# A change to a kernel

A Trainium2 kernel in raw Bass. Each change is traced through the code before it is run; then its result is given, and at the end why.

## The inputs

From the reference program:

~~~python
D_MODEL = 1024
BATCH = 1
SEQ = 2048
DEPTH = 2
DEC_BATCH = 8
DEC_SEQ = 1
PAST_LEN = 16384
PAGE_SIZE = 128
N_EVEN = (DEPTH + 1) // 2
N_ODD = DEPTH // 2
RMS_EPS = 1e-6
NORM_EPS = 1e-5
RET_HEADS = 4
RET_DK = D_MODEL // RET_HEADS // 2
RET_DV = D_MODEL // RET_HEADS
RET_QK_WIDTH = RET_HEADS * RET_DK
RET_V_WIDTH = RET_HEADS * RET_DV
RET_CHUNK = 128
ROPE_BASE = 10000.0
S5_GROUP = 16
S5_WIDTH = D_MODEL
S5_GROUPS = S5_WIDTH // S5_GROUP
S5_STATE = 64
S5_DT_MIN = 1e-3
S5_DT_MAX = 1e-1
HG_HEAD_DIM = 128
HG_WIDTH = D_MODEL
HG_HEADS = HG_WIDTH // HG_HEAD_DIM
HG_CHUNK = 64
MIX0_WIDTH = RET_V_WIDTH + S5_WIDTH
IN0_WIDTH = 2 * RET_QK_WIDTH + 2 * RET_V_WIDTH + 2 * S5_WIDTH
SPLIT0 = (RET_QK_WIDTH, 2 * RET_QK_WIDTH, 2 * RET_QK_WIDTH + RET_V_WIDTH,
          2 * RET_QK_WIDTH + 2 * RET_V_WIDTH, 2 * RET_QK_WIDTH + 2 * RET_V_WIDTH + S5_WIDTH)
IN1_WIDTH = 4 * HG_WIDTH
kernel_name = "retnet_s5_hgrn2_hybrid_step"
~~~

The reference program's inputs, by name, type and shape:

~~~text
x_prompt: float32 [1, 2048, 1024]
x_sample: float32 [8, 1, 1024]
state_ret: float32 [1, 8, 4, 128, 256]
state_s5_re: float32 [1, 8, 64, 64]
state_s5_im: float32 [1, 8, 64, 64]
state_hgrn: float32 [1, 8, 8, 128, 128]
norm_w: float32 [2, 1024]
final_norm_w: float32 [1024]
w_in0: float32 [1, 1024, 5120]
ret_gn_w: float32 [1, 1024]
s5_lam_re: float32 [1, 64, 64]
s5_lam_im: float32 [1, 64, 64]
s5_log_dt: float32 [1, 64]
s5_b_re: float32 [1, 64, 64, 16]
s5_b_im: float32 [1, 64, 64, 16]
s5_c_re: float32 [1, 64, 16, 64]
s5_c_im: float32 [1, 64, 16, 64]
s5_d: float32 [1, 1024]
s5_glu_w: float32 [1, 1024, 1024]
s5_glu_b: float32 [1, 1024]
w_out0: float32 [1, 2048, 1024]
w_in1: float32 [1, 1024, 4096]
hg_lower_bounds: float32 [2, 1024]
hg_norm_w: float32 [1, 1024]
w_out1: float32 [1, 1024, 1024]
~~~

## The kernel

This version passes the check below. Parts that the changes do not touch are left out, as marked.

~~~python
from contextlib import ExitStack, contextmanager
import concourse.bass as bass
from concourse import mybir
F32 = mybir.dt.float32
F32R = mybir.dt.float32r
ACT = mybir.ActivationFunctionType
ALU = mybir.AluOpType
P = 128
D = 1024
KD = D // P
T = 2048
NT = T // P
NS = 8
# ... lines 14 to 16 left out
CREDIT = 16
# ... lines 18 to 20 left out
NPAIR = NG // 2
GC = 16
NP = 64
HALF = T // 2
NTH = NT // 2
CHH = HALF // L8
UCH = NS + 1 + CHH + 1 + NS
YCH = UCH - NS - 1
XC = CHH + 1
# ... lines 30 to 37 stand in the diff
    shape = list(ap.shape)
    shape[axis] = n
    return ap.broadcast_to(shape)
def pipelined(eng, front, back, count=NT):
    front(0, 0, 0)
    with eng.Fori(0, count // 2 - 1) as i:
        front(i * 2 + 1, i, 1)
        back(i * 2, i, 0)
        front(i * 2 + 2, i + 1, 0)
        back(i * 2 + 1, i, 1)
    front(count - 1, count // 2 - 1, 1)
    back(count - 2, count // 2 - 1, 0)
@contextmanager
def semaphores(nc, tag):
    made = []
    def sem(name):
        made.append(nc.alloc_semaphore(name=f"{tag}_{name}"))
        return made[-1]
# ... lines 56 to 66 stand in the diff
    else:
        with eng.Fori(0, n) as i:
            body(i)
def project_s5(nc, a, x_in, z, y_dram, out_p, out_s):
# ... lines 71 to 73 left out
    IN = NS + 1 + CHH
    STEPS = 17
    EV, BLKS = 4, 6
    with ExitStack() as ctx:
        def sb(name, shape, dt=F32):
# ... lines 79 to 86 left out
        w_raw = [sb(f"w_raw{i}", [P, KD, P]) for i in range(2)]
        w_hi = [sb(f"w_hi{i}", [P, KD, P], F32R) for i in range(2)]
        w_lo = [sb(f"w_lo{i}", [P, KD, P], F32R) for i in range(2)]
        xt = [sb(f"xt{i}", [P, D]) for i in range(2)]
        xn = [sb(f"xn{i}", [P, D]) for i in range(2)]
# ... lines 92 to 97 left out
        room = shared[:]
# ... lines 99 to 125 left out
        mag8, cos8, sin8 = (sb(n, [P, NPAIR]) for n in ("mag8", "cos8", "sin8"))
        turn_re, turn_im = sb("turn_re", [P, NPAIR, XC]), sb("turn_im", [P, NPAIR, XC])
# ... lines 128 to 136 left out
        gs = [in_x(UP, 2, P) for _ in range(2)]
        u = [in_x(2 * UP, UCH) for _ in range(2)]
        h_stack = in_x(UP, 2, YCH)
        y = [[in_x(2, YCH) for _ in range(UP)] for _ in range(2)]
        m_re, m_im, h_in, h_turned = (in_x(UP, 2, XC) for _ in range(4))
        ps = ctx.enter_context(nc.psum_tensor("p0_psum", [P, 8, BLK], F32))
        const_ld, s5_ld = sem("const_ld"), sem("s5_ld")
        x_ld, w_ld = [sem(f"x_ld{i}") for i in range(4)], [sem(f"w_ld{i}") for i in range(2)]
# ... lines 145 to 151 stand in the diff
         ev_done, zeroed, waited) = (sem(n) for n in (
             "sq_done", "rms_done", "rstd_done", "eps_set", "xn_done", "tp_done", "hi_done", "lo_done", "w_hi_done",
             "w_lo_done", "blk_done", "ev_done", "zeroed", "waited"))
        slot_ld = [sem(f"slot_ld{i}") for i in range(2)]
        wt_st, k_st, g_st = ([sem(f"{n}_st{i}") for i in range(2)] for n in ("wt", "k", "g"))
        y_st = [sem(f"y_st{i}") for i in range(2)]
        zero_st, kmat_st, out_st = sem("zero_st"), sem("kmat_st"), sem("out_st")
        (chain, dt_done, mag_done, red_done, sin_done, setup_done, prod_done, wg_done, w_done, wt_mm, wt_done,
         k_mm, k_done, g_done, x_mm, step_done, hs_done, y_mm, y_done) = (
             sem(n) for n in ("chain", "dt_done", "mag_done", "red_done", "sin_done", "setup_done", "prod_done",
                              "wg_done", "w_done", "wt_mm", "wt_done", "k_mm", "k_done", "g_done", "x_mm",
                              "step_done", "hs_done", "y_mm", "y_done"))
        def tiles_of(hf):
            return [(t, NTH * hf + t, P) for t in range(NTH)] + ([(NTH, NT, NS)] if hf == 0 else [])
# ... lines 166 to 181 left out
        def stores_before(hf, s):
            return CREDIT + sum(store_units(h, k) for h in range(2) for k in range(s % 2, N_P0, 2) if (h, k) < (hf, s))
        block = ctx.enter_context(nc.Block())
        @block.sync
# ... lines 186 to 193 stand in the diff
                    sp.wait_ge(xn_done, no - 3)
                sp.dma_start(x_of(no)[0:n, :], x_in["x"][tile, :, :] if n == P else x_in["s"])\
                    .then_inc(x_ld[slot_of(no)], 16)
            load_x(0, *tiles_of(0)[0])
            sp.dma_start(wrow[:], a["norm_w"][0].unsqueeze(0).broadcast_to([P, D])).then_inc(const_ld, 16)
            load_x(0, *tiles_of(0)[1])
            sp.dma_start(ident[:], a["ident"]).then_inc(const_ld, 16)
            for t in tiles_of(0)[2:4]:
                load_x(0, *t)
            for par in range(2):
                sp.dma_start(w_raw[par][:], a["w_in0"][par]).then_inc(w_ld[par], 16)
            for t in tiles_of(0)[4:7]:
                load_x(0, *t)
# ... lines 207 to 209 left out
            for c in range(2):
                for q in range(2):
                    sp.dma_start(s_stack[c * NP:(c + 1) * NP, :, q, :], a["s5_s0"][q * NP:(q + 1) * NP, c, :, :])\
# ... lines 213 to 218 stand in the diff
            def load_unit(half, n, i, par):
                def at(n, per):
                    return slice(n * per, (n + 1) * per) if isinstance(n, int) else bass.ds(n * per, per)
# ... lines 222 to 229 left out
            def strips(hf, s0, n, job):
                def two(i):
                    for par in range(2):
                        s = i * 2 + (s0 + par)
                        sp.wait_ge(w_lo_done, i * 2 + (hf * N_P0 + s0 + par + 1))
                        if not (isinstance(i, int) and s0 + 2 * i + 2 == N_P0):
                            sp.dma_start(w_raw[par][:], a["w_in0"][i * 2 + (s0 + par + 2)]).then_inc(w_ld[par], 16)
                        elif hf == 0:
                            sp.dma_start(w_raw[par][:], a["w_in0"][par]).then_inc(w_ld[par], 16)
# ... lines 239 to 243 left out
                        if job == "setup":
                            for e in range(2):
                                j = i * 4 + (2 * (s0 - SETUP_0) + 2 * par + e)
                                sp.wait_ge(k_done, i * 4 + (2 * (s0 - SETUP_0) + 2 * par + e + 3))
                                sp.dma_start(kpad[bass.ds(i * 8 + 2 * (2 * (s0 - SETUP_0) + 2 * par + e), 2), :, P:2 * P]
                                             .rearrange("g ch x -> (g ch) x"), kt[e][:]).then_inc(k_st[e], 16)
                                sp.wait_ge(g_done, i * 4 + (2 * (s0 - SETUP_0) + 2 * par + e + 1))
                                sp.dma_start(g_dram[j], g_stack[e].rearrange("p q t o -> p q (t o)"))\
                                    .then_inc(g_st[e], 16)
# ... lines 253 to 263 left out
            def kmats():
                sp.wait_ge(zero_st, 16)
                for e in range(2):
                    sp.wait_ge(k_st[e], 16 * (NPAIR // 2) + CREDIT)
                    sp.wait_ge(g_st[e], 16 * (NPAIR // 2) + CREDIT)
                    sp.wait_ge(wt_st[e], 16 * (NPAIR // 2) + CREDIT)
                for r in range(L8):
# ... lines 271 to 281 stand in the diff
                    sp.wait_ge(k_done, NPAIR + 2)
                    sp.wait_ge(kmat_st, 16 * L8)
                strips(0, s0, n, job)
            sp.wait_ge(hs_done, NU + 1)
            sp.dma_start(out_s, s_new[:]).then_inc(out_st, 16)
            for t in tiles_of(1)[EARLY:]:
                load_x(1, *t)
            for s0, n, job in STRETCHES[1]:
                if job == "unit":
                    sp.wait_ge(xn_done, 2 * NTH + 1)
# ... lines 292 to 297 left out
            for par in range(2):
                sp.wait_ge(y_st[par], 64 * NU + CREDIT)
        @block.gpsimd
        def _(pool):
            for hf in range(2):
                with pool.Fori(0, N_P0 // 2) as i:
                    for par in range(2):
                        pool.wait_ge(w_ld[par], i * 16 + (16 * (N_P0 // 2) * hf + 16))
                        pool.wait_ge(blk_done, i * (6 - 2 * hf) + (blocks_before(hf, par) - (3, 2)[hf]))
                        pool.sem_inc(waited, 1)
                        pool.tensor_copy(w_hi[par][:], w_raw[par][:]).then_inc(w_hi_done, 1)
                        pool.wait_ge(w_hi_done, i * 2 + (N_P0 * hf + par + 1))
                        pool.tensor_tensor(w_lo[par][:], w_raw[par][:], w_hi[par][:].bitcast(F32),
                                           ALU.subtract).then_inc(w_lo_done, 1)
        @block.scalar
        def _(act):
            for par in range(2):
                act.sem_inc(stored[par], CREDIT)
                act.sem_inc(wt_st[par], CREDIT)
                act.sem_inc(y_st[par], CREDIT)
# ... lines 318 to 320 left out
            def square(hf, t, tile, n):
                no, par = no_of(hf, t), no_of(hf, t) % 2
                act.wait_ge(x_ld[slot_of(no)], 16 * loads_of(no))
                if hf == 0 and no >= 2:
                    act.wait_ge(tp_done, no - 1)
                if hf:
                    act.wait_ge(rstd_done, no - 1)
                junk = xn[par] if hf == 0 else unused
                act.activation(junk[0:n, :], x_of(no)[0:n, :], ACT.Square, scale=D ** -0.5,
                               accum_out=stat[par][0:n, 0:1]).then_inc(sq_done, 1)
                act.wait_ge(sq_done, no + 1)
                act.activation(stat[par][0:n, 1:2], stat[par][0:n, 0:1], ACT.Sqrt, bias=eps[0:n, :])\
                    .then_inc(rms_done, 1)
            def high(hf, t, tile, n):
                no, par = no_of(hf, t), no_of(hf, t) % 2
                act.wait_ge(tp_done, no + 1)
                if hf:
                    act.wait_ge(blk_done, blocks_before(0, N_P0 - 1) + (t * P + n - 1) // 344 + 1)
                act.activation(h_hi[:, :, t * P:t * P + n], tp_view(par, n), ACT.Copy).then_inc(hi_done, 1)
# ... lines 340 to 350 stand in the diff
                for front, back in zip(tiles[1:], tiles):
                    square(hf, *front)
                    high(hf, *back)
                high(hf, *tiles[-1])
            def evict(hf, s0, i, par):
                act.wait_ge(stored[par], i * store_units(hf, s0) + stores_before(hf, s0 + par))
                for b, (c0, n) in enumerate(HBLOCKS[hf]):
                    act.wait_ge(blk_done, i * (6 - 2 * hf) + (blocks_before(hf, s0 + par) + b + 1))
                    bank = ps[:, b if hf == 0 else 2 * par + b, :]
                    if s0 >= N_U:
                        act.activation(out_flat[par][:, c0:c0 + n], bank[:, 0:n], ACT.Copy).then_inc(ev_done, 1)
                        continue
                    n = min(HALF, c0 + n) - c0
                    o = out_buf[par][:, ::-1, NS + 1 + c0 // L8:NS + 1 + (c0 + n) // L8]
                    ins = act.activation(o.rearrange("p l c -> p c l"),
                                         bank[:, 0:n].rearrange("p (c l) -> p c l", l=L8), ACT.Copy)
                    if hf == 0 and b == 2:
                        act.activation(out_buf[par][:, 0, 0:NS], bank[:, n:n + NS], ACT.Copy)
                        ins = act.activation(out_buf[par][:, L8 - 1, UCH - NS:UCH], bank[:, n:n + NS], ACT.Copy)
                    ins.then_inc(ev_done, 1)
                if s0 < N_U:
                    return
                act.wait_ge(ev_done, i * (6 - 2 * hf) + (blocks_before(hf, s0 + par + 1) - BLKS + EV))
                k = bass.ds(i * 2 + (s0 + par - N_U), 1) if not isinstance(i, int) else \
                    slice(i * 2 + s0 + par - N_U, i * 2 + s0 + par - N_U + 1)
                act.dma_start(z["z"][hf * NTH:(hf + 1) * NTH, :, k, :].rearrange("t p s c -> p t (s c)"),
                              out_flat[par][:, 0:HALF].rearrange("p (t c) -> p t c", c=P)).then_inc(stored[par], 16)
                if hf == 0:
                    act.dma_start(z["zs"][:, k, :].rearrange("p s c -> p (s c)"), out_flat[par][:, HALF:COLS[0]])\
                        .then_inc(stored[par], 16)
            def strips(hf, s0, n, job):
                def two(i):
                    for par in range(2):
                        evict(hf, s0, i, par)
                        if job == "setup":
                            for e in range(2):
                                at = 2 * (s0 - SETUP_0) + 2 * par + e
                                act.wait_ge(wt_mm, i * 4 + (at + 1))
                                act.wait_ge(wt_st[e], i * 32 + (16 * (at // 2) + CREDIT))
# ... lines 390 to 392 left out
                                act.dma_start(wt_dram[i * 4 + at], wt[e]).then_inc(wt_st[e], 16)
                        if job == "unit":
                            act.wait_ge(y_mm, i * 2 + (NU * hf + par + 3))
                            act.wait_ge(y_st[par], i * 64 + (64 * (NU // 2) * hf + CREDIT))
# ... lines 397 to 409 left out
                                     .rearrange("o t c -> t o c"), y[par][jj][:, c, :]).then_inc(y_st[par], 16)
            act.wait_ge(eps_set, 1)
# ... lines 412 to 428 stand in the diff
                strips(1, s0, n, job)
            for par in range(2):
                act.wait_ge(stored[par], stores_before(1, N_P0 - 2 + par) + 16)
        @block.vector
        def _(dve):
            def normalise(hf, t, tile, n):
                no, par = no_of(hf, t), no_of(hf, t) % 2
                dve.wait_ge(rms_done, no + 1)
                dve.reciprocal(stat[par][0:n, 2:3], stat[par][0:n, 1:2]).then_inc(rstd_done, 1)
                dve.wait_ge(rstd_done, no + 1)
                dve.scalar_tensor_tensor(out=normed(no)[0:n, :], in0=x_of(no)[0:n, :],
                                         scalar=stat[par][0:n, 2:3], in1=wrow[0:n, :],
                                         op0=ALU.mult, op1=ALU.mult).then_inc(xn_done, 1)
            def low(hf, t, tile, n):
                no, par = no_of(hf, t), no_of(hf, t) % 2
                dve.wait_ge(hi_done, no + 1)
                cols = slice(t * P, t * P + n)
                dve.tensor_tensor(h_lo[:, :, cols], tp_view(par, n), h_hi[:, :, cols].bitcast(F32),
                                  ALU.subtract).then_inc(lo_done, 1)
# ... lines 448 to 458 stand in the diff
                for front, back in zip(tiles[1:], tiles):
                    normalise(hf, *front)
                    low(hf, *back)
                low(hf, *tiles[-1])
            dve.memset(eps[:], RMS_EPS).then_inc(eps_set, 1)
            for par in range(2):
                dve.memset(out_flat[par], 0.0)
                dve.memset(w_apart[par][:], 0.0)
                dve.sem_inc(k_st[par], CREDIT)
                dve.sem_inc(g_st[par], CREDIT)
            dve.memset(zeros[:], 0.0).then_inc(zeroed, 1)
            dve.sem_inc(k_done, 2)
# ... lines 471 to 473 left out
            def link(ins):
                links[0] += 1
                ins.then_inc(chain, 1)
                dve.wait_ge(chain, links[0])
# ... lines 478 to 493 left out
            dve.tensor_scalar(mabs[:], mabs[:], -1.0, PI / 2, ALU.mult, ALU.add).then_inc(red_done, 1)
# ... lines 495 to 526 left out
            dve.tensor_tensor(d_diag, bcast(d_in[:], 2, GC), bcast(diag[:], 1, NPAIR), ALU.mult)\
                .then_inc(setup_done, 1)
            dve.wait_ge(setup_done, 1)
            dve.tensor_copy(cos8[:], cos[:])
            dve.tensor_copy(sin8[:], sin[:])
            link(dve.tensor_copy(mag8[:], mag[:]))
            for _ in range(3):
                dve.tensor_tensor(t0[:], cos8[:], cos8[:], ALU.mult)
                dve.tensor_tensor(t1[:], sin8[:], sin8[:], ALU.mult)
                dve.tensor_tensor(turns[:], cos8[:], sin8[:], ALU.mult)
                link(dve.tensor_tensor(red[:], mag8[:], mag8[:], ALU.mult))
# ... lines 538 to 566 stand in the diff
            link(ins)
            for c in range(2):
# ... lines 569 to 574 stand in the diff
                    bcast(base[:, :, bass.ds(j, 1), :].rearrange("p c j h -> p c (j h)"), 2, L8),
                    bcast(bcast(power[:, bass.ds(j, 1), c, first:first + L8].rearrange("p j k -> p (j k)"), 1, 2), 3,
                          GC), ALU.mult)
# ... lines 578 to 585 left out
            def tables(j, i, par):
                dve.wait_ge(k_mm, j + 1)
                if not isinstance(j, int) or j:
                    dve.wait_ge(g_done, j)
# ... lines 590 to 599 left out
                dve.wait_ge(g_st[par], i * 16 + CREDIT)
                dve.wait_ge(prod_done, j * 3 + 3)
                for q in range(2):
                    rows = slice(q * NP, (q + 1) * NP)
                    dve.tensor_tensor(g_stack[par][0:NP, q], prod[0][rows, 0], prod[1][rows, 1], ALU.add)
                    ins = dve.tensor_tensor(g_stack[par][NP:P, q], prod[0][rows, 1], prod[1][rows, 0], ALU.subtract)
                ins.then_inc(g_done, 1)
            def take_k(j, i, par):
                dve.wait_ge(k_mm, j + 3)
                dve.wait_ge(k_st[par], i * 16 + CREDIT)
                dve.tensor_copy(kt[par][:, GC:P], ps[0:2 * GC, 6 + par, GC:P])
                dve.tensor_tensor(kt[par][:, 0:GC], ps[0:2 * GC, 6 + par, 0:GC],
                                  d_diag[:, bass.ds(j, 1), :].rearrange("p j o -> p (j o)"),
# ... lines 613 to 620 stand in the diff
                got = ps[:, 4:4 + UP, 0:2 * IN].rearrange("p j (c n) -> p j c n", c=2)
                re, im = bcast(turn_re[:, pairs, :], 2, 2), bcast(turn_im[:, pairs, :], 2, 2)
                done = [0]
# ... lines 624 to 652 left out
                for q in range(2):
# ... lines 654 to 656 left out
                    step(dve.tensor_tensor(h_stack[NP:P, :, q, 0:XC], m_re[rows, :, 1, :], m_im[rows, :, 0, :],
                                           ALU.add))
                step(dve.tensor_tensor(h_last[:, 0, pairs], m_re[:, :, 0, CHH], m_im[:, :, 1, CHH], ALU.subtract))
                step(dve.tensor_tensor(h_last[:, 1, pairs], m_re[:, :, 1, CHH], m_im[:, :, 0, CHH], ALU.add))
                assert done[0] == STEPS, done
                dve.tensor_copy(h_stack[:, :, :, XC:YCH], s_stack[:, pairs, :, :]).then_inc(hs_done, 1)
            def units(half):
                with dve.Fori(0, NU // 2) as i:
                    for par in range(2):
                        unit(half, i, par)
            for e in range(2):
                dve.wait_ge(wt_st[e], 16 * (NPAIR // 2) + CREDIT)
                dve.wait_ge(g_st[e], 16 * (NPAIR // 2) + CREDIT)
            dve.wait_ge(k_done, NPAIR + 2)
            link(dve.memset(h_in[:, :, :, 0], 0.0))
            dve.sem_inc(step_done, 1)
            dve.sem_inc(hs_done, 1)
            units(0)
            prelude(1)
            units(1)
        @block.tensor
        def _(pe):
# ... lines 679 to 682 left out
            def turn_tiles(hf, first, last):
                for t, _, n in tiles_of(hf)[first:last]:
                    no, par = no_of(hf, t), no_of(hf, t) % 2
                    pe.wait_ge(xn_done, no + 1)
# ... lines 687 to 691 left out
                    ins.then_inc(tp_done, 1)
            def prelude(hf):
                if hf:
                    pe.wait_ge(y_done, NU + 1)
                turn_tiles(hf, 0, TURNED[hf][0])
            def strip(hf, s0, i, par):
                pe.wait_ge(w_lo_done, i * 2 + (N_P0 * hf + s0 + par + 1))
                for b, (c0, n) in enumerate(HBLOCKS[hf]):
                    if s0 == 0 and par == 0:
                        if b:
                            turn_tiles(hf, TURNED[hf][b - 1], TURNED[hf][b])
                        pe.wait_ge(lo_done, min(no_of(hf, (c0 + n + P - 1) // P), no_of(hf, len(tiles_of(hf)))))
# ... lines 704 to 732 left out
            def strips(hf, s0, n, job):
                def two(i):
                    for par in range(2):
# ... lines 736 to 740 left out
                        if job == "setup":
                            for e in range(2):
# ... lines 743 to 749 left out
                                pe.wait_ge(k_done, i * 4 + (at + 1))
# ... lines 751 to 758 left out
            for s0, n, job in STRETCHES[0]:
                if job == "unit":
                    pe.wait_ge(wt_done, NPAIR + 2)
                    pe.wait_ge(k_done, NPAIR + 2)
# ... lines 763 to 766 left out
def combine(nc, tag, mix, n_k, w_out, x_in, x_out, norm_w):
    with ExitStack() as ctx:
        def sb(name, shape, dt=F32):
# ... lines 770 to 784 left out
        wrow, xn = staging[0], staging[1:3]
        w_ld, m_ld = [sem(f"w_ld{i}") for i in range(len(slots))], [sem(f"m_ld{i}") for i in range(2)]
# ... lines 787 to 790 left out
        def tiles(eng, body, first=0):
# ... lines 792 to 797 left out
        def _(sp):
            for k in range(n_k):
                if k >= len(slots):
                    sp.wait_ge(w_lo_done, k - len(slots) + 1)
                sp.dma_start(slots[k % len(slots)], w_out[k * P:(k + 1) * P, :]).then_inc(w_ld[k % len(slots)], 16)
# ... lines 803 to 805 left out
            sp.dma_start(wrow[:], norm_w.unsqueeze(0).broadcast_to([P, D])).then_inc(const_ld, 16)
# ... lines 807 to 816 left out
        def _(pool):
            pool.sem_inc(m_lo_done, 2)
            def tile(t, i, par, n):
                pool.wait_ge(m_hi_done, t + 1)
                pool.tensor_tensor(m_lo[par][:, :, 0:n], m_raw[par][:, :, 0:n],
                                   m_hi[par][:, :, 0:n].bitcast(F32), ALU.subtract).then_inc(m_lo_done, 1)
            tiles(pool, tile)
        @block.tensor
        def _(pe):
# ... lines 826 to 849 left out
        def _(dve):
            dve.memset(eps[:], RMS_EPS).then_inc(eps_set, 1)
            for k in range(n_k):
                dve.wait_ge(w_hi_done, k + 1)
                dve.tensor_tensor(wo_lo[:, k, :], slots[k % len(slots)],
                                  wo_hi[:, k, :].bitcast(F32), ALU.subtract).then_inc(w_lo_done, 1)
            dve.sem_inc(sum_done, 2)
            dve.wait_ge(const_ld, 16)
            def tile(t, i, par, n):
                dve.wait_ge(mm_done, t + 3)
                dve.wait_ge(x_ld[par], i * 16 + 16)
                dve.wait_ge(stored[par], i * 16 + CREDIT)
                dve.tensor_tensor(xo[par][0:n, :], psum[0:n, par, :, :].rearrange("p h c -> p (h c)"),
                                  xi[par][0:n, :], ALU.add).then_inc(sum_done, 1)
# ... lines 864 to 871 left out
        def _(act):
            for par in range(2):
                act.sem_inc(stored[par], CREDIT)
                act.sem_inc(xn_st[par], CREDIT)
            for k in range(n_k):
                act.wait_ge(w_ld[k % len(slots)], 16 * (k // len(slots) + 1))
# ... lines 878 to 883 left out
            def high(t, i, par, n=P):
                act.wait_ge(m_ld[par], i * 16 + 16)
                act.wait_ge(mm_done, t + 1)
                act.activation(m_hi[par][:, :, 0:n], m_raw[par][:, :, 0:n], ACT.Copy).then_inc(m_hi_done, 1)
            def finish(t, i, par, n=P):
# ... lines 889 to 891 left out
                act.wait_ge(xn_st[par], i * 16 + CREDIT)
# ... lines 893 to 899 left out
                act.dma_start(dst, xn[par][0:n, :]).then_inc(xn_st[par], 16)
# ... lines 901 to 913 left out
            for done in (stored, xn_st):
                act.wait_ge(done[0], 16 * (NT // 2 + 1) + CREDIT)
                act.wait_ge(done[1], 16 * (NT // 2) + CREDIT)
def retention_glu(nc, a, z, y_dram, mix, out_p, out_s):
    gammas = [1.0 - 2.0 ** (-5.0 - h) for h in range(RH)]
    with ExitStack() as ctx:
        def sb(name, shape, dt=F32):
            return ctx.enter_context(nc.sbuf_tensor(f"rg_{name}", shape, dt))
        def two(name, shape, dt=F32):
# ... lines 923 to 935 left out
        w_raw, w_hi, w_lo = sb("w_raw", [P, 2, KD, P]), two("w_hi", [P, KD, P], F32R), two("w_lo", [P, KD, P], F32R)
# ... lines 937 to 949 left out
        ld, stored, w_ld, z_ld, g_stored = ([sem(f"{n}{i}") for i in range(2)] for n in (
# ... lines 951 to 986 left out
        def _(sp):
# ... lines 988 to 1004 left out
            def load_strip(g):
                if g >= 2:
                    sp.wait_ge(w_lo_done, g - 1)
                sp.dma_start(w_raw[:, g % 2], a["glu_w"][g % KD]).then_inc(w_ld[g % 2], 16)
            def load_gate(g):
# ... lines 1010 to 1012 left out
                sp.dma_start(zg[:, g % 2, 0:HALF].rearrange("p (t c) -> p t c", c=P),
                             z["z"][hf * NTH:(hf + 1) * NTH, :, s, :].rearrange("t p c -> p t c")).then_inc(z_ld[g % 2], 16)
# ... lines 1015 to 1080 left out
        def _(pool):
# ... lines 1082 to 1107 left out
            def split(g):
                par = g % 2
                pool.wait_ge(w_ld[par], 16 * (g // 2 + 1))
                if g >= 2:
                    pool.wait_ge(blk_done, block_no(g - 1, 0))
                pool.tensor_copy(w_hi[par][:], w_raw[:, par]).then_inc(w_hi_done, 1)
                pool.wait_ge(w_hi_done, g + 1)
                pool.tensor_tensor(w_lo[par][:], w_raw[:, par], w_hi[par][:].bitcast(F32), ALU.subtract)\
                    .then_inc(w_lo_done, 1)
# ... lines 1117 to 1133 left out
        def _(act):
# ... lines 1135 to 1156 left out
            def high(hf, r):
                act.wait_ge(y_ld[r % 4], 16 * ((KD * hf + r) // 4 + 1))
                for c0, c1, l, s in row_views(hf, r):
                    ins = act.activation(h_hi[:, r, c0:c1].rearrange("p (c t) -> p c t", t=l), s, ACT.Copy)
                    ins.then_inc(y_hi_done, 1)
# ... lines 1162 to 1202 left out
        def _(dve):
# ... lines 1204 to 1237 left out
            def low(hf, r):
                views = row_views(hf, r)
                dve.wait_ge(y_hi_done, 2 * min(KD * hf + r + 1, KD) + max(0, KD * hf + r + 1 - KD))
                for c0, c1, l, s in views:
                    ins = dve.tensor_tensor(h_lo[:, r, c0:c1].rearrange("p (c t) -> p c t", t=l), s,
                                            h_hi[:, r, c0:c1].bitcast(F32).rearrange("p (c t) -> p c t", t=l),
                                            ALU.subtract)
                ins.then_inc(y_lo_done, 1)
# ... lines 1246 to 1328 left out
            dve.tensor_scalar(k_nat[0][0:NS, :, :], ps_k[0:NS], float(P) ** -0.5, None, ALU.mult).then_inc(k_done, 1)
            dve.wait_ge(k_done, NT + 1)
# ... lines 1331 to 1342 left out
            for h in range(RH):
                dve.wait_ge(s_ld[h], 16)
                for c in range(NS // 2):
                    dve.wait_ge(kv_mm, h * (NS // 2) + c + 1)
                    s = s_state[h][:, 2 * c:2 * c + 2, :]
                    dve.scalar_tensor_tensor(out=s, in0=s, scalar=gammas[h],
                                             in1=ps_s[:, 2 * (c % 2):2 * (c % 2) + 2, :],
                                             op0=ALU.mult, op1=ALU.add).then_inc(kv_done, 1)
# ... lines 1351 to 1360 left out
        def _(pe):
# ... lines 1362 to 1373 left out
            def scores(t):
                pe.wait_ge(k_done, t + 1)
# ... lines 1376 to 1489 left out
def project_hgrn(nc, a, x_in, z, mix, out_p, out_s, x_out):
    SUB = 32
# ... lines 1492 to 1498 left out
    with ExitStack() as ctx:
        def sb(name, shape, dt=F32):
            return ctx.enter_context(nc.sbuf_tensor(f"p1_{name}", shape, dt))
        def two(name, shape, dt=F32):
# ... lines 1503 to 1505 left out
        w_raw, w_hi, w_lo = two("w_raw", [P, KD, P]), two("w_hi", [P, KD, P], F32R), two("w_lo", [P, KD, P], F32R)
        xt, xn, stat = two("xt", [P, D]), two("xn", [P, D]), two("stat", [P, 3])
# ... lines 1508 to 1511 left out
        e_b, top, tot, rtot, low, one_less, less_one = (sb("e_b", [P, 2, KD]), sb("top", [P, KD]), sb("tot", [P, KD]),
# ... lines 1513 to 1517 left out
        i_nat, k_nat, score, o_nat, square, log_f = (sb(n, [P, H4, P]) for n in (
# ... lines 1519 to 1538 left out
        w_ld, stored = ([sem(f"{n}{i}") for i in range(2)] for n in ("w_ld", "stored"))
# ... lines 1540 to 1568 left out
        def tiles_of(hf):
            return [(t, NTH * hf + t, P) for t in range(NTH)] + ([(NTH, NT, NS)] if hf == 0 else [])
# ... lines 1571 to 1602 left out
        def _(sp):
            def load_x(hf, t, tile, n):
                no = no_of(hf, t)
                if no >= 4:
                    sp.wait_ge(tp_done, no - 3)
                sp.dma_start(x_slot[no % 4][0:n, :], x_in["xn"][tile, :, :] if n == P else x_in["xns"])\
                    .then_inc(x_ld[no % 4], 16)
# ... lines 1610 to 1630 left out
            def strip(g):
                if g + 2 < N_STRIPS:
                    sp.wait_ge(w_lo_done, g + 1)
                    sp.dma_start(w_raw[g % 2][:], a["w_in1"][(g + 2) % N_P1]).then_inc(w_ld[g % 2], 16)
# ... lines 1635 to 1644 stand in the diff
                load_x(0, *t)
            for g in range(BEGIN):
# ... lines 1647 to 1680 left out
            for k in range(OUT + N_OUT):
# ... lines 1682 to 1687 left out
                for e in range(2):
# ... lines 1689 to 1696 left out
                    if e == 1:
                        if k == BEFORE_B + 1:
                            sp.dma_start(raw_d[:], z["zs"]).then_inc(d_ld, 16)
                            sp.wait_ge(tp_done, N_A + NTH)
# ... lines 1701 to 1706 left out
                        if k == OWN_END + 1:
# ... lines 1708 to 1711 left out
                            sp.dma_start(wrow[:], a["final_norm_w"].unsqueeze(0).broadcast_to([P, D])).then_inc(final_ld, 16)
# ... lines 1713 to 1740 left out
        def _(pool):
            def split(g):
                par = g % 2
                pool.wait_ge(w_ld[par], 16 * (g // 2 + 1))
                if g >= 2:
                    pool.wait_ge(blk_done, blocks_to(g - 1))
                pool.tensor_copy(w_hi[par][:], w_raw[par][:]).then_inc(w_hi_done, 1)
                pool.wait_ge(w_hi_done, g + 1)
                pool.tensor_tensor(w_lo[par][:], w_raw[par][:], w_hi[par][:].bitcast(F32), ALU.subtract)\
                    .then_inc(w_lo_done, 1)
# ... lines 1751 to 1771 left out
            def own_gates():
# ... lines 1773 to 1779 left out
                pool.tensor_tensor(own_f, own_f, rows(low), ALU.add).then_inc(f_done, 1)
# ... lines 1781 to 1783 left out
            def split_mixed(c):
# ... lines 1785 to 1790 left out
                pool.tensor_tensor(m_lo[c % 2][:, :, 0:n], m_raw[c % 2][:, :, 0:n], m_hi[c % 2][:, :, 0:n].bitcast(F32),
                                   ALU.subtract).then_inc(m_lo_done, 1)
            def weights(rows):
# ... lines 1794 to 1801 stand in the diff
                for e in range(2):
                    if slot(k, e) is not None and slot(k, e) + 1 < N_STRIPS:
                        split(slot(k, e) + 1)
# ... lines 1805 to 1817 left out
        def _(act):
            def high(hf, t, tile, n):
                no, par = no_of(hf, t), no_of(hf, t) % 2
                act.wait_ge(tp_done, no + 1)
                if hf:
                    act.wait_ge(blk_done, blocks_to(N_P1 - 1) + (t * P + n - 1) // 344 + 1)
                act.activation(h_hi[:, :, t * P:t * P + n], tp_view(hf, par, n), ACT.Copy).then_inc(hi_done, 1)
            def prelude(hf):
                for t in tiles_of(hf):
                    high(hf, *t)
# ... lines 1828 to 1854 left out
            def turned_keys(n):
                act.wait_ge(kt_mm, n + 1)
                act.activation(k_nat[:], ps_s, ACT.Copy).then_inc(k_done, 1)
# ... lines 1858 to 1866 left out
            def exps(n):
# ... lines 1868 to 1873 left out
                for j in range(NSUB):
                    k = k_ref[par][:, j, :, 0:SUB * (j + 1)]
# ... lines 1876 to 1884 stand in the diff
                act.wait_ge(o_copied, HH)
                for h in range(HH):
                    ins = act.activation(square[0:NS, h % H4, :], o_all[:, h, :], ACT.Square, scale=P ** -0.5,
# ... lines 1888 to 1923 left out
        def _(dve):
            def lower(hf, t, tile, n):
# ... lines 1926 to 1928 left out
                dve.tensor_tensor(h_lo[:, :, cols], tp_view(hf, par, n), h_hi[:, :, cols].bitcast(F32),
                                  ALU.subtract).then_inc(lo_done, 1)
            def prelude(hf):
                for t in tiles_of(hf):
                    lower(hf, *t)
            def evict(g, blocks):
                if g is None:
                    return
                hf, par = half_of(g), g % 2
                for b, (c0, n) in enumerate(HBLOCKS[hf]):
                    if b not in blocks:
                        continue
                    if b == 0 and g >= 2:
                        dve.wait_ge(stored[par], store_count(g))
                    dve.wait_ge(blk_done, blocks_to(g) + b + 1)
                    dve.tensor_copy(out_buf[par][:, c0:c0 + n], ps[:, b, 0:n])\
                        .then_inc(ev_done, 1)
            links = [0]
            def link(ins):
                links[0] += 1
                ins.then_inc(chain, 1)
                dve.wait_ge(chain, links[0])
# ... lines 1951 to 1963 left out
            def relative(n):
# ... lines 1965 to 1972 left out
                split = c[:].rearrange("p h (j s) -> p (h j) s", s=SUB)
                dve.tensor_tensor(q_ref[par][:].rearrange("p h (j s) -> p (h j) s", s=SUB), split,
                                  bcast(split[:, :, MID], 2, SUB), ALU.subtract).then_inc(rel_done, 1)
                for j in range(NSUB):
                    m = SUB * (j + 1)
                    dve.tensor_tensor(k_ref[par][:, j, :, 0:m], bcast(c[:, :, SUB * j + MID], 2, m),
                                      c[:, :, 0:m], ALU.subtract).then_inc(rel_done, 1)
# ... lines 1980 to 2007 left out
            def queries(n):
                par = n % 2
# ... lines 2010 to 2019 stand in the diff
            link(dve.tensor_tensor(e_b[:], e_b[:], bcast(rtot[:], 1, 2), ALU.mult))
            link(dve.tensor_tensor(low[:], e_b[:, 0], e_b[:, 1], ALU.add))
            link(dve.tensor_tensor(low[:], low[:], e_b[:, 0], ALU.subtract))
            link(dve.tensor_scalar(less_one[:], low[:], -1.0, None, ALU.add))
            dve.tensor_scalar(one_less[:], low[:], -1.0, 1.0, ALU.mult, ALU.add).then_inc(low_done, 1)
# ... lines 2025 to 2048 left out
            def add_own(h, c):
# ... lines 2050 to 2052 left out
                dve.tensor_tensor(s, s, ps_kv, ALU.add).then_inc(kv_done, 1)
# ... lines 2054 to 2065 left out
            def add_out(c):
# ... lines 2067 to 2071 left out
                dve.tensor_tensor(xo[par][0:n, :], ps[0:n, 2 * par:2 * par + 2, :].rearrange("p h c -> p (h c)"),
                                  xi[par][0:n, :], ALU.add).then_inc(sum_done, 1)
# ... lines 2074 to 2090 left out
            for k in range(OUT + N_OUT + 1):
# ... lines 2092 to 2127 left out
                evict(slot(k, 1), (2,))
                if k == LAST_STRIP:
                    weights(range(4, KD))
                if out_tile(k - 1) is not None:
                    norm_out(k - 1 - OUT)
# ... lines 2133 to 2142 stand in the diff
                        pe.wait_ge(lo_done, no - 1)
                    for k in range(KD):
                        ins = pe.transpose(tp_view(hf, par, n)[:, k, :], x_slot[no % 4][0:n, k * P:(k + 1) * P],
                                           ident[0:n, 0:n])
                    ins.then_inc(tp_done, 1)
            def strip(g):
                if g is None:
                    return
                hf, s, par = half_of(g), g % N_P1, g % 2
                pe.wait_ge(w_lo_done, g + 1)
                for b, (c0, n) in enumerate(HBLOCKS[hf]):
# ... lines 2154 to 2159 stand in the diff
                        pe.wait_ge(ev_done, before)
                    bank = ps[:, b, 0:n]
# ... lines 2162 to 2190 left out
            def outputs(n):
                par = n % 2
                pe.wait_ge(k_done, n + 1)
# ... lines 2194 to 2217 left out
            def turn_own(h):
                if h == 0:
                    pe.wait_ge(dk_done, 1)
                    pe.wait_ge(lo_done, N_A + NTH)
# ... lines 2222 to 2248 left out
            def out_part(c, half):
# ... lines 2250 to 2259 left out
                for k in range(KD):
                    for j, (m, w) in enumerate(((m_hi, wo_hi), (m_hi, wo_lo), (m_lo, wo_hi))):
                        ins = pe.matmul(ps[0:n, 2 * par + half, :], m[par][:, k, 0:n],
                                        w[:, k, half * BLK:(half + 1) * BLK],
# ... lines 2264 to 2275 stand in the diff
                if 0 <= k - 1 < N_HG:
                    turn_k(k - 1)
# ... lines 2278 to 2299 left out
        return nc.dram_tensor(name, shape, F32, kind="Internal").ap()
# ... lines 2301 to 2333 left out
        "w_in1": by_group(strips(f("w_in1")[0])), "hg_bounds": f("hg_lower_bounds").reshape(2, KD, P).transpose(2, 0, 1),
# ... lines 2335 to 2386 left out
~~~

## The check

Each version is built for the chip and then run in the instruction-level simulator with its race detector on. The run must end, and the outputs must be finite and agree with the reference within bounds. A version can fail by a data race, a semaphore race, a deadlock, NaN or inf, wrong values, a read of memory that it has not written, or a refusal by the build. The simulator fills memory that was never written with NaN and refuses most reads of bytes that still belong to an earlier tile. The race detector takes semaphore waits and drains, with what follows from them, as order. Queue order serves between TensorE's matmuls and transposes, except in the row-tile case below; on another engine it does not order a compute instruction's write after an earlier compute instruction's read, whatever the distance. It also counts as data races, when nothing orders them, two engines on one PSUM bank and 32-partition quadrant, reads included; two matmuls from different row tiles of one tiling mode into one bank and quadrant; and two Pool instructions in which different Q7 cores both read or both write the same 16 partitions, the cores being counted from each operand's start partition. A wait on an engine's compute instruction covers its earlier compute instructions. Most reads of SBUF or PSUM bytes last written under another tensor's name are refused, padding included.

## Change 1, to the kernel above

~~~diff
--- before.py
+++ after.py
@@ -30,8 +30,7 @@
 COLS = (HALF + NS, HALF)
 HBLOCKS = (((0, 344), (344, 344), (688, 344)), ((0, 512), (512, 512)))
 N_U, N_P0 = KD, 40
-STRETCHES = (((0, 2, None), (2, 2, None), (4, 2, None), (6, 2, "setup"), (8, 14, "setup"), (22, 2, None),
-              (24, 16, "unit")),
+STRETCHES = (((0, 2, None), (2, 2, None), (4, 4, "setup"), (8, 12, "setup"), (20, 4, None), (24, 16, "unit")),
              ((0, 2, None), (2, 6, None), (8, 2, None), (10, 16, "unit"), (26, 12, None), (38, 2, None)))
 def bcast(ap, axis, n):
     ap = ap.unsqueeze(axis)
@@ -56,11 +55,10 @@
     yield sem
     nc.clear_and_free_semaphores(made)
     nc.all_engine_barrier()
-SETUP_0 = 6
-NORM_B = 22
+SETUP_0 = 4
 UP = 2
 NU = NPAIR // UP
-TURNED = ((5, 7, 9), (6, 8))
+TURNED = ((5, 7, 9), (4, 8))
 def rounds(eng, n, body):
     if n == 1:
         body(0)
@@ -145,7 +143,8 @@
         a_slots = [xt[0][:], xt[1][:], turn_re[:].rearrange("p j c -> p (j c)")[:, 0:D],
                    turn_im[:].rearrange("p j c -> p (j c)")[:, 0:D]]
         b_slots = [xt[0][:], xt[1][:], xn[0][:], xn[1][:]]
-        unused = room[:, 2 * D:3 * D]
+        spare, bt_room = [room[:, i * D:(i + 1) * D] for i in range(4)], room[:, 2 * D:3 * D]
+        unused = room[:, 6400:6400 + D]
         EARLY = 4
         stored = [sem(f"stored{i}") for i in range(2)]
         (sq_done, rms_done, rstd_done, eps_set, xn_done, tp_done, hi_done, lo_done, w_hi_done, w_lo_done, blk_done,
@@ -186,8 +185,10 @@
         def _(sp):
             def load_x(hf, t, tile, n):
                 no = no_of(hf, t)
-                if hf and t < EARLY:
-                    sp.wait_ge(setup_done, 2)
+                if hf and t < 2:
+                    sp.wait_ge(xn_done, (NTH + 1, NTH - 2)[t])
+                elif hf and t < EARLY:
+                    sp.wait_ge(tp_done, (NTH + 1, NTH)[t - 2])
                 elif hf:
                     sp.wait_ge(tp_done, no - EARLY + 1)
                 elif no >= 4:
@@ -213,6 +214,8 @@
                         .then_inc(s5_ld, 16)
             for t in tiles_of(0)[7:]:
                 load_x(0, *t)
+            for t in tiles_of(1)[:EARLY]:
+                load_x(1, *t)
             sp.wait_ge(zeroed, 1)
             sp.dma_start(kpad[:, :, 0:P].rearrange("(j g) ch x -> (g ch) j x", g=2), bcast(zeros[:], 1, NPAIR))\
                 .then_inc(zero_st, 16)
@@ -271,11 +274,7 @@
                     sp.dma_start(kmat[:, r * GC:(r + 1) * GC, :], kpad[:, :, (r + 1) * GC:(r + 1) * GC + P])\
                         .then_inc(kmat_st, 16)
             for s0, n, job in STRETCHES[0]:
-                if s0 == NORM_B:
-                    for t in tiles_of(1)[:EARLY]:
-                        load_x(1, *t)
                 if job == "unit":
-                    sp.wait_ge(xn_done, NTH + 1 + EARLY)
                     kmats()
                     for par in range(2):
                         sp.wait_ge(stored[par], stores_before(0, N_U + par))
@@ -340,11 +339,11 @@
             def prelude(hf):
                 tiles = tiles_of(hf)
                 if hf:
-                    high(hf, *tiles[0])
-                    for front, back in zip(tiles[EARLY:], tiles[1:]):
-                        square(hf, *front)
-                        high(hf, *back)
-                    for t in tiles[NTH + 1 - EARLY:]:
+                    for t in tiles[:EARLY]:
+                        high(hf, *t)
+                    for t in tiles[EARLY:]:
+                        square(hf, *t)
+                    for t in tiles[EARLY:]:
                         high(hf, *t)
                     return
                 square(hf, *tiles[0])
@@ -412,17 +411,17 @@
             prelude(0)
             act.wait_ge(s5_ld, 16 * N_S5)
             act.activation(dt_[:], log_dt[:], ACT.Exp).then_inc(dt_done, 1)
+            act.wait_ge(zeroed, 1)
+            evict(0, 0, 0, 0)
             act.wait_ge(chain, 1)
             act.activation(mag[:], t0[:], ACT.Exp).then_inc(mag_done, 1)
             act.wait_ge(red_done, 2)
             act.activation(sin[:], red[:], ACT.Sin)
             act.activation(cos[:], mabs[:], ACT.Sin).then_inc(sin_done, 1)
-            act.wait_ge(zeroed, 1)
-            for s0, n, job in STRETCHES[0]:
-                if s0 == NORM_B:
-                    act.wait_ge(setup_done, 2)
-                    for t in tiles_of(1)[:EARLY]:
-                        square(1, *t)
+            for t in tiles_of(1)[:EARLY]:
+                square(1, *t)
+            evict(0, 0, 0, 1)
+            for s0, n, job in STRETCHES[0][1:]:
                 strips(0, s0, n, job)
             prelude(1)
             for s0, n, job in STRETCHES[1]:
@@ -448,11 +447,11 @@
             def prelude(hf):
                 tiles = tiles_of(hf)
                 if hf:
-                    low(hf, *tiles[0])
-                    for front, back in zip(tiles[EARLY:], tiles[1:]):
-                        normalise(hf, *front)
-                        low(hf, *back)
-                    for t in tiles[NTH + 1 - EARLY:]:
+                    for t in tiles[:EARLY]:
+                        low(hf, *t)
+                    for t in tiles[EARLY:]:
+                        normalise(hf, *t)
+                    for t in tiles[EARLY:]:
                         low(hf, *t)
                     return
                 normalise(hf, *tiles[0])
@@ -538,29 +537,7 @@
                 dve.tensor_tensor(cos8[:], t0[:], t1[:], ALU.subtract)
                 dve.tensor_scalar(sin8[:], turns[:], 2.0, None, ALU.mult)
                 link(dve.tensor_copy(mag8[:], red[:]))
-            dve.memset(turn_re[:, :, 0], 1.0)
-            dve.memset(turn_im[:, :, 0], 0.0)
-            dve.tensor_copy(turn_re[:, :, 1], cos8[:])
-            link(dve.tensor_copy(turn_im[:, :, 1], sin8[:]))
-            def further(k, jl, jn):
-                shape = [P, jn, k]
-                ta, tb, tc, td = (o[:, 0:jn * k].rearrange("p (j k) -> p j k", k=k) for o in (xt[0], xt[1], xn[0], xn[1]))
-                js, near, far = slice(jl, jl + jn), slice(1, k + 1), slice(k + 1, 2 * k + 1)
-                at_re = turn_re[:, js, k:k + 1].broadcast_to(shape)
-                at_im = turn_im[:, js, k:k + 1].broadcast_to(shape)
-                dve.tensor_tensor(ta, turn_re[:, js, near], at_re, ALU.mult)
-                dve.tensor_tensor(tb, turn_im[:, js, near], at_im, ALU.mult)
-                dve.tensor_tensor(tc, turn_re[:, js, near], at_im, ALU.mult)
-                link(dve.tensor_tensor(td, turn_im[:, js, near], at_re, ALU.mult))
-                dve.tensor_tensor(turn_re[:, js, far], ta, tb, ALU.subtract)
-                link(dve.tensor_tensor(turn_im[:, js, far], tc, td, ALU.add))
-            k = 1
-            while k < CHH:
-                for part in range(max(1, k * NPAIR // D)):
-                    jn = min(NPAIR, D // k)
-                    further(k, part * jn, jn)
-                k *= 2
-            s_tmp = xt[0][:, 0:2 * NPAIR * NS].rearrange("p (c j n) -> p c j n", c=2, n=NS)
+            s_tmp = bt_room[:, 0:2 * NPAIR * NS].rearrange("p (c j n) -> p c j n", c=2, n=NS)
             for c in range(2):
                 dve.tensor_tensor(s_new[:, c], s_old[:, c], bcast(l_same[:, c, :], 2, NS), ALU.mult)
                 ins = dve.tensor_tensor(s_tmp[:, c], s_old[:, 1 - c], bcast(l_swap[:, c, :], 2, NS), ALU.mult)
@@ -569,6 +546,8 @@
                 ins = dve.tensor_tensor(s_new[:, c], s_new[:, c], s_tmp[:, c], ALU.add)
             ins.then_inc(setup_done, 1)
             dve.wait_ge(setup_done, 2)
+            for t in tiles_of(1)[:EARLY]:
+                normalise(1, *t)
             def power_products(j, base, first, tmp, c):
                 return dve.tensor_tensor(
                     tmp[c],
@@ -613,8 +592,30 @@
                                   ALU.add).then_inc(k_done, 1)
             pipelined(dve, tables, take_k, NPAIR)
             take_k(NPAIR - 1, NPAIR // 2 - 1, 1)
-            for t in tiles_of(1)[:EARLY]:
-                normalise(1, *t)
+            dve.wait_ge(k_done, NPAIR + 2)
+            dve.wait_ge(g_done, NPAIR)
+            dve.memset(turn_re[:, :, 0], 1.0)
+            dve.memset(turn_im[:, :, 0], 0.0)
+            dve.tensor_copy(turn_re[:, :, 1], cos8[:])
+            link(dve.tensor_copy(turn_im[:, :, 1], sin8[:]))
+            def further(k, jl, jn):
+                shape = [P, jn, k]
+                ta, tb, tc, td = (o[:, 0:jn * k].rearrange("p (j k) -> p j k", k=k) for o in spare)
+                js, near, far = slice(jl, jl + jn), slice(1, k + 1), slice(k + 1, 2 * k + 1)
+                at_re = turn_re[:, js, k:k + 1].broadcast_to(shape)
+                at_im = turn_im[:, js, k:k + 1].broadcast_to(shape)
+                dve.tensor_tensor(ta, turn_re[:, js, near], at_re, ALU.mult)
+                dve.tensor_tensor(tb, turn_im[:, js, near], at_im, ALU.mult)
+                dve.tensor_tensor(tc, turn_re[:, js, near], at_im, ALU.mult)
+                link(dve.tensor_tensor(td, turn_im[:, js, near], at_re, ALU.mult))
+                dve.tensor_tensor(turn_re[:, js, far], ta, tb, ALU.subtract)
+                link(dve.tensor_tensor(turn_im[:, js, far], tc, td, ALU.add))
+            k = 1
+            while k < CHH:
+                for part in range(max(1, k * NPAIR // D)):
+                    jn = min(NPAIR, D // k)
+                    further(k, part * jn, jn)
+                k *= 2
             def unit(half, i, par):
                 base, pairs = i * (2 * STEPS) + (NU * half + par) * STEPS + 1, bass.ds(i * (2 * UP) + UP * par, UP)
                 at = i * 2 + (NU * half + par)
@@ -1635,10 +1636,12 @@
                 if g:
                     store_strip(g - 1)
             sp.dma_start(ident[:], a["ident"]).then_inc(ident_ld, 16)
-            for t in tiles_of(0)[:4]:
+            for t in tiles_of(0)[:2]:
                 load_x(0, *t)
-            for par in range(2):
-                sp.dma_start(w_raw[par][:], a["w_in1"][par]).then_inc(w_ld[par], 16)
+            sp.dma_start(w_raw[0][:], a["w_in1"][0]).then_inc(w_ld[0], 16)
+            for t in tiles_of(0)[2:4]:
+                load_x(0, *t)
+            sp.dma_start(w_raw[1][:], a["w_in1"][1]).then_inc(w_ld[1], 16)
             for d, s in ((causal, "causal"), (eye8, "eye8"), (bounds, "hg_bounds"), (head_w, "hg_norm_w")):
                 sp.dma_start(d[:], a[s]).then_inc(const_ld, 16)
             for t in tiles_of(0)[4:]:
@@ -1794,8 +1797,8 @@
                 for r in rows:
                     pool.wait_ge(wo_ld[wo_slot(r)], 16)
                     pool.tensor_copy(wo_hi[:, r, :], wo_raw[r]).then_inc(wo_hi_done, 1)
+            split(0)
             pool.wait_ge(const_ld, 16 * N_CONST)
-            split(0)
             for g in range(BEGIN):
                 split(g + 1)
             for k in range(OUT + N_OUT):
@@ -1876,9 +1879,9 @@
                     act.wait_ge(rel_done, n * PIECES + (j + 3))
                     act.activation(k, k, ACT.Exp).then_inc(expk_done, 1)
             act.wait_ge(eps_set, 1)
+            prelude(0)
             act.wait_ge(chain, 2)
             act.activation(e_b[:], bounds[:], ACT.Exp).then_inc(eb_done, 1)
-            prelude(0)
             act.wait_ge(low_done, 1)
             log_gates(0)
             def square_own():
@@ -2010,10 +2013,10 @@
                 dve.wait_ge(expq_done, n + 1)
                 dve.tensor_tensor(q_ref[par][:], q_ref[par][:], raw[par][:, 0:H4, :], ALU.mult).then_inc(qref_done, 1)
             dve.memset(eps[:], RMS_EPS).then_inc(eps_set, 1)
+            prelude(0)
             dve.wait_ge(const_ld, 16 * N_CONST)
             link(dve.tensor_tensor(top[:], bounds[:, 0], bounds[:, 1], ALU.max))
             link(dve.tensor_tensor(bounds[:], bounds[:], bcast(top[:], 1, 2), ALU.subtract))
-            prelude(0)
             dve.wait_ge(eb_done, 1)
             link(dve.tensor_tensor(tot[:], e_b[:, 0], e_b[:, 1], ALU.add))
             link(dve.reciprocal(rtot[:], tot[:]))
@@ -2133,10 +2136,10 @@
         @block.tensor
         def _(pe):
             pe.wait_ge(ident_ld, 16)
-            def prelude(hf):
+            def prelude(hf, first, last):
                 if hf:
                     pe.wait_ge(ev_done, blocks_to(N_P1))
-                for t, _, n in tiles_of(hf):
+                for t, _, n in tiles_of(hf)[first:last]:
                     no, par = no_of(hf, t), no_of(hf, t) % 2
                     pe.wait_ge(x_ld[no % 4], 16 * (no // 4 + 1))
                     if t >= 2:
@@ -2154,6 +2157,8 @@
                     if s == 0 and hf:
                         pe.wait_ge(lo_done, N_A + NTH)
                     elif s == 0:
+                        if b:
+                            prelude(0, TURNED[0][b - 1], TURNED[0][b])
                         pe.wait_ge(lo_done, min(no_of(hf, (c0 + n + P - 1) // P), no_of(hf, len(tiles_of(hf)))))
                     before = blocks_to(g - 1) + b + 1 if g else 0
                     if before:
@@ -2264,12 +2269,12 @@
                                         start=(k == 0 and j == 0), stop=(k == KD - 1 and j == 2))
                 if half:
                     ins.then_inc(mm_done, 1)
-            prelude(0)
+            prelude(0, 0, TURNED[0][0])
             for g in range(BEGIN):
                 strip(g)
             for k in range(OUT + N_OUT):
                 if k == BEFORE_B:
-                    prelude(1)
+                    prelude(1, 0, NTH)
                 strip(slot(k, 0))
                 if out_tile(k) is not None:
                     out_part(k - OUT, 0)
~~~

### Trace

1. Hunks in order.
- STRETCHES[0]: setup covers strips 4–7 and 8–19; None 20–23; unit 24–39.
- SETUP_0 = 4; NORM_B goes; TURNED half 1 = (4, 8).
- `spare` = room[0:4096] in four parts; `bt_room` = room[2048:3072]; `unused` moves to room[6400:7424].
- load_x half 1: waits on `xn_done`/`tp_done` replace `setup_done`; the four early loads move to the SP preamble.
- SP unit branch: `sp.wait_ge(xn_done, NTH + 1 + EARLY)` removed.
- ACT and DVE prelude(1) reordered; ACT strip 0, early squares and strip 1 reordered.
- `s_tmp` goes to bt_room; early normalise moves before tables; the turn tables move after take_k, with `spare` as scratch.
- project_hgrn: load order, split(0), prelude(0) before bounds, PE prelude split by TURNED[0].

2. Setup count. Two pairs per strip: (4 + 12) × 2 = 32. `NPAIR // 2` = 16 stores per parity match `16 * (NPAIR // 2) + CREDIT`. First pair at strip 4: at = 2·(4−4) = 0; stretch 8 begins at pair 8; its last trip i=5, par=1, e=1 gives 20+8+3 = 31. Indices are complete.

3. Early loads. Are the four destinations free? Half 0 uses a_slots (xt0, xt1, turn_re, turn_im); half 1 uses b_slots (xt0, xt1, xn0, xn1). Tile 8 is the last in xt0: `xn_done` 9. Tile 5 is the last in xt1: `xn_done` 6. xn0 last holds normalised tile 8, read by PE: `tp_done` 9. xn1 last holds tile 7: `tp_done` 8. The waits (NTH+1, NTH−2) = (9, 6) and (9, 8) are those numbers. For t=0, `xn_done` 9 also follows the square, through rms_done. Closed.

4. Can SP stall there for ever? `tp_done` 9 needs PE strip 0, block 2, with TURNED[0] = (5,7,9). That strip needs w_raw[0], already requested, and the half-0 tiles, all issued earlier. ACT and DVE prelude(0) need nothing later from SP. No cycle.

5. ACT order: dt, evict strip 0, mag, sin, squares 9–12, evict strip 1. square 9 waits rstd_done 8 and square 10 waits 9, both from half 0. square 11 waits rstd_done 10, from DVE normalise(1,0), which follows setup_done 2. After prelude(0), DVE needs only dt, mag and sin from ACT up to setup_done 2, all issued earlier, and normalise(1,0) also needs rms_done 10, from square 9, issued before square 11. PE may wait for strip 1's eviction, but the setup before normalise shows no PE wait. `zeroed` precedes evict, so the out_flat memset is ordered. No deadlock.

6. prelude(1). PE turns tiles 0–3, block 0 waits lo_done = no 13, then block 1 turns 4–7. ACT does high 0–3, square 4–7, high 4–7; DVE mirrors with low, normalise, low. square no=14 waits rstd_done 13, i.e. normalise tile 4, after low 0–3, which need PE's first four transposes only. Loads 4–7 wait tp_done 10–13, all available. It runs through.

7. project_hgrn. PE turns 0–4, then 5–6 before block 1 and 7–8 before block 2. Block waits are lo_done 3, 6 (688/128 rounded up) and 9, each met by tiles already turned. SP load 8 waits tp_done 5, reached in the first part. split(0) waits w_ld[0], issued before loads 4 onward. Half 1 has its own tp_view and waits ev_done, consistent with half 0 using banks outside strip banks; the tp_view lines are left out. ACT's chain wait and DVE's links move alike past prelude(0), and neither prelude needs them. The global TURNED[0] covers nine tiles. Closed on the printed lines.

8. s_tmp in bt_room. It is written and read before tables begin, with link and setup_done waits between. `unused` at 6400 is written by ACT during DVE setup; the layout lines are left out. The 1024 columns begin past the printed in_x total: gs 1024, u 1168, h_stack 548, y 1096, m/h 2064, sum 5900.

9. Turn tables. They now write `spare`, room[0:4096], after `k_done` NPAIR+2 and `g_done` NPAIR. Both semaphores are DVE's own. Who else touches those bytes then? The later lines wait `wt_st` and `g_st` in full before `dve.memset(h_in...)`, which indicates that the region DVE reuses still feeds SP's g_stack and ACT's wt stores. `further` runs ahead of those waits. g_done says that g_stack was written, not that the DMA has read it.

10. The other side: the next DMA writer. SP's unit branch runs kmats (waits zero_st, k_st, g_st, wt_st), then `stored`, then the unit loads. Every one of those can be met once DVE's last take_k and tables and the strips are done; none follows `further`. The removed `xn_done` 13 was the only printed wait on SP tied to DVE's progress after take_k. It guarded room[2048:3072] against the old square junk. Does a load target lie in room[0:4096]? gs and u come first among the printed in_x buffers, 2192 columns; with few columns ahead they sit in the first 4096. The in_x body and load_unit's waits are left out, so the overlap is strongly indicated rather than printed.

11. Could another order close it? PE's printed waits ahead of its unit stretch are on wt_done and k_done, not on the turn tables. DVE's `sem_inc(step_done, 1)` and `sem_inc(hs_done, 1)` come after `further`, so a wait of SP on those, or on what follows them, would order SP; gs and u are PE operands, so PE's y_mm count is the natural gate for their reloads, and its first two counts are credited. The Trainium skill's DMA page gives only completion semaphores as order for DMAs; none runs from `further` to the loads.

12. Weighing. Waits, counts and slot reuse elsewhere close. The exposed place is the scratch in room[0:4096], written by DVE while in-flight stores or the next unit loads may use the same bytes, with the SP guard removed. The forecast is a data race there; the hidden layout leaves substantial doubt.

Verdict before the run: it fails with a data race (chance of passing: 45 in 100).

### Result

The version failed with a data race.

~~~text
RaceCondition: Single-core race (core 0)
WRITE(p0_shared) without proper synchronization with prior op READ(p0_shared) which is DVE instruction #769, but this WRITE is only synchronized with DVE instructions through #718. The current op is SDMA packets on HWDGE queue of SP (qSPDynamicHW) engines 0,1,2,3,4,5,6,7,8,9,10,11,12,13,14,15 (#188 on engine 0).
Prior Instruction I-2383 : DVE TensorTensor wait:S[p0_chain]>=71 out=[dt.float32@p0_turn_re_set+2129:[[4128, 128], [129, 16], [1, 64]]] in=[dt.float32@p0_shared_set:[[9600, 128], [1, 1024]], dt.float32@p0_shared_set+1024:[[9600, 128], [1, 1024]]] op=AluOpType.subtract 
Current Instruction I-484 :  SP DMACopy wait:S[p0_kmat_st]>=128 out=[dt.float32@p0_shared_set:[[9600, 128], [256, 2], [1, 256]]] in=[dt.float32@wt_s5_set:[[256, 128], [32768, 2], [1, 256]]] queue=qSPDynamicHW mode=Copy oob_is_err=True cce_op=AluOpType.bypass single_packet=False ant_dge_precooked=True  update:S[p0_slot_ld0]+=16
~~~

## Trying a fix

Step 10 found it: DVE #769 is the subtract in the last `further` call, reading `spare`; SP's I-484 writes that `p0_shared` range, ordered only through #718, the last `take_k`. SP needs a wait covering the tables; `hs_done` 1 follows their final `link`.

~~~diff
--- before.py
+++ after.py
@@ -280,4 +280,5 @@
                         sp.wait_ge(stored[par], stores_before(0, N_U + par))
                     sp.wait_ge(k_done, NPAIR + 2)
+                    sp.wait_ge(hs_done, 1)
                     sp.wait_ge(kmat_st, 16 * L8)
                 strips(0, s0, n, job)
~~~

DVE raises `hs_done` first after the turn tables and the linked `h_in` memset, so count 1 orders every `spare` access before the unit loads. DVE reaches it using setup strips and stores that SP issued earlier, so no cycle shows. The later count NU + 1 is unchanged. The remaining risk is a hidden overlap of `unused` at 6400 with a unit buffer, or another fault behind this one; the direct match with the message outweighs it. Chance of passing: 80 in 100.

The patched version passed the check.

The run confirms that a wait on `hs_done` 1 ahead of the unit loads removes the race; it was not run on a chip. Of the stores that DVE waits for before `hs_done`, those counted by `wt_st` are issued by ACT, not by SP; `kmats` has already waited for them in full, so the new wait still closes no cycle. The patch cures the fault and keeps every hunk of the change. It gives up the overlap of the table build with the unit loads and with SP work queued behind the wait. Another place to mend is `spare`, given columns that no unit load writes and no store in flight still reads, though that layout is left out.

## Why change 1 failed

Before the change the scratch of `further` was `xt` and `xn`, whose next loads waited for `setup_done` 2, raised after the tables. On a chip the load could overwrite scratch before it is read: a real hazard.

The trace in hindsight. The forecast was right, by the right cause: steps 9 to 11 decided it, DVE scratch in `room[0:4096]` against SP's unit loads. Step 11 also named `hs_done` as a count that would order SP, the one the patched version uses.

Step 10 calls the removed wait for 13 SP's only printed tie to DVE's progress after `take_k`. That holds only ahead of the unit loads, since `sp.wait_ge(hs_done, NU + 1)` is printed too but comes after them. Before the change the count of 13 followed the early normalise after `take_k`. Putting that line back would not help, since normalise now reaches 13 before `tables`. Step 10 expected the overlap in `gs` and `u`, and said itself that the layout is left out; the target's two runs of 256 have the shape of `gs`, but the source `wt_s5` points to another weight slot, not printed.

Step 8's sum of 5900 leaves out whatever precedes `gs`, so it proved nothing about `unused`. Step 9's concern over in-flight stores did not show: the patched version keeps the scratch in place and the `wt_st` and `g_st` waits after `further`, and it passed.

Step 6 is false in "square no=14 waits rstd_done 13, i.e. normalise tile 4": by the counting of step 5, `rstd_done` 13 comes from normalise of tile 3, which is now done early, and it is square no=15 that waits for tile 4; its conclusion stands.

To carry over. When a computation moves later on one engine and its scratch lies in a shared buffer, find the accesses to those columns on either side of its new place, DMAs included, and check that a chain of waits orders the moved instructions themselves against each of them, not only the instructions before them.
